# A change to a kernel

A Trainium2 kernel in raw Bass. Each change is traced through the code before it is run; then its result is given, and at the end why.

## The inputs

From the reference program:

~~~python
D_MODEL = 2048
BATCH = 1
SEQ = 256
DEPTH = 1
DEC_BATCH = 8
DEC_SEQ = 8
PAST_LEN = 2048
PAGE_SIZE = 128
MIX_WIDTH = D_MODEL
LRU_WIDTH = MIX_WIDTH // 2
LRU_HEADS = 8
LRU_BLOCK = LRU_WIDTH // LRU_HEADS
CONV_W = 4
LRU_C = 8.0
ATTN_WIDTH = MIX_WIDTH - LRU_WIDTH
HEAD_DIM = 128
N_HEADS = ATTN_WIDTH // HEAD_DIM
N_KV_HEADS = 2
GROUP = N_HEADS // N_KV_HEADS
WINDOW = 128
ROPE_THETA = 10000.0
D_FF = 5504
N_MOD = 9
EPS = 1e-6
NEG = -1e30
IN_SPLITS = (LRU_WIDTH, 2 * LRU_WIDTH, 2 * LRU_WIDTH + N_HEADS * HEAD_DIM,
             2 * LRU_WIDTH + (N_HEADS + N_KV_HEADS) * HEAD_DIM)
IN_COLS = 2 * LRU_WIDTH + (N_HEADS + 2 * N_KV_HEADS) * HEAD_DIM
kernel_name = 'hymba_rglru_swa_macaron_step'
_drawn_inputs = setup_inputs
def setup_inputs(seed: int = 0) -> dict:
    key = jax.random.key(seed)
    ks = iter(jax.random.split(key, 40))
    f32 = jnp.float32
    L = DEPTH
    def nrm(shape, scale):
        return jax.random.normal(next(ks), shape, f32) * scale
    u = jax.random.uniform(next(ks), (L, LRU_WIDTH), f32, 0.9, 0.999)
    return {
        'x_prompt': nrm((BATCH, SEQ, D_MODEL), 1.0),
        'x_sample': nrm((DEC_BATCH, DEC_SEQ, D_MODEL), 1.0),
        'c_prompt': nrm((BATCH, D_MODEL), 1.0),
        'c_sample': nrm((DEC_BATCH, D_MODEL), 1.0),
        'state_conv': nrm((L, DEC_BATCH, CONV_W - 1, LRU_WIDTH), 1.0),
        'state_lru': nrm((L, DEC_BATCH, LRU_WIDTH), 0.5),
        'cache_k_win': nrm((L, DEC_BATCH, WINDOW, N_KV_HEADS, HEAD_DIM), 1.0),
        'cache_v_win': nrm((L, DEC_BATCH, WINDOW, N_KV_HEADS, HEAD_DIM), 1.0),
        'ada_w': nrm((L, D_MODEL, N_MOD * D_MODEL), 0.5 * D_MODEL ** -0.5),
        'ada_b': nrm((L, N_MOD * D_MODEL), 0.02),
        'norm_ffn1': 1.0 + nrm((L, D_MODEL), 0.05),
        'norm_mix': 1.0 + nrm((L, D_MODEL), 0.05),
        'norm_ffn2': 1.0 + nrm((L, D_MODEL), 0.05),
        'ffn1_w_gate': nrm((L, D_MODEL, D_FF), D_MODEL ** -0.5),
        'ffn1_w_up': nrm((L, D_MODEL, D_FF), D_MODEL ** -0.5),
        'ffn1_w_down': nrm((L, D_FF, D_MODEL), D_FF ** -0.5),
        'w_in': nrm((L, D_MODEL, IN_COLS), D_MODEL ** -0.5),
        'conv_w': nrm((L, CONV_W, LRU_WIDTH), CONV_W ** -0.5),
        'conv_b': nrm((L, LRU_WIDTH), 0.02),
        'lru_w_a': nrm((L, LRU_HEADS, LRU_BLOCK, LRU_BLOCK), LRU_BLOCK ** -0.5),
        'lru_b_a': nrm((L, LRU_HEADS, LRU_BLOCK), 0.02),
        'lru_w_x': nrm((L, LRU_HEADS, LRU_BLOCK, LRU_BLOCK), LRU_BLOCK ** -0.5),
        'lru_b_x': nrm((L, LRU_HEADS, LRU_BLOCK), 0.02),
        'lru_lambda': jnp.log(u) - jnp.log1p(-u),
        'attn_sinks': nrm((L, N_HEADS), 1.0),
        'w_out': nrm((L, MIX_WIDTH, D_MODEL), MIX_WIDTH ** -0.5),
        'ffn2_w_gate': nrm((L, D_MODEL, D_FF), D_MODEL ** -0.5),
        'ffn2_w_up': nrm((L, D_MODEL, D_FF), D_MODEL ** -0.5),
        'ffn2_w_down': nrm((L, D_FF, D_MODEL), D_FF ** -0.5),
        'norm_final': 1.0 + nrm((D_MODEL,), 0.05),
    }
def setup_inputs(seed=0):
    import zlib
    import numpy as np
    out = dict(_drawn_inputs(seed))
    spreads = {}
    factors = {'norm_ffn1': 7.835, 'norm_ffn2': 7.506, 'lru_b_a': 8.0, 'lru_b_x': 8.0, 'attn_sinks': 8.0}
    for name, (base, spread) in spreads.items():
        noise = np.random.default_rng([zlib.crc32(name.encode()), seed]).standard_normal(out[name].shape)
        drawn = base * np.exp(spread * noise) if base else spread * noise
        out[name] = __import__('jax').numpy.asarray(drawn.astype(out[name].dtype))
    for name, factor in factors.items():
        out[name] = (out[name] * factor).astype(out[name].dtype)
    return out
~~~

## The kernel

This version passes the check below. Parts that the changes do not touch are left out, as marked.

~~~python
from contextlib import ExitStack
import concourse.bass as bass
from concourse import mybir
ALU = mybir.AluOpType
ACT = mybir.ActivationFunctionType
AX = mybir.AxisListType
F32 = mybir.dt.float32
F32R = mybir.dt.float32r
P = 128
D = 2048
KB = D // P
SEQ = 256
NB = 8
DS = 8
SAMP = NB * DS
T = SEQ + SAMP
NC_ = NB + 1
D_FF = 5504
FB = D_FF // P
CB = 8
CHUNKS = FB // CB
# ... lines 22 to 26 left out
NKV = 2
GRP = NH // NKV
WIN = 128
N_MOD = 9
EPS = 1e-6
# ... lines 32 to 39 left out
ACC = 4
# ... lines 41 to 51 left out
U_MIX = U_F1 + CHUNKS * CH_U + TAIL_U
G_MIX = G_C1 + (CHUNKS - 1) * CH_G + TAIL_G
# ... lines 54 to 58 left out
U_END = U_F2 + CHUNKS * CH_U + TAIL_U
ACT_FREED = 4 * LH
X_OUT = (CHUNKS + 1) * KB
X_F2 = X_OUT + KB
H_BASE = (0, KB, 3 * KB)
Q = KB // 4
# ... lines 65 to 67 left out
SUMMED = (0, KB, 2 * KB - 1, 3 * KB - 2)
SET_UP = 2
def mixer_plan():
    order = [(24 + kv, "k", kv, 0) for kv in range(NKV)] + [(26 + kv, "v", kv, 0) for kv in range(NKV)]
    for kv in range(NKV):
        order += [(16 + GRP * kv + h, "q", kv, h) for h in range(GRP)]
        for h in range(GRP):
            order += [(GRP * kv + h, "x", kv, h), (LH + GRP * kv + h, "y", kv, h)]
    groups, freed, by = [], [], {"V": G_MIX, "A": 0}
    for _, kind, _, _ in order:
        groups.append(G_MIX + len(freed))
        for _ in range(3 if kind == "y" else 1):
            who = "A" if kind in "xy" else "V"
            by[who] += 1
# ... lines 82 to 87 stand in the diff
C_SCONV = C_ADAB + N_MOD * KB
C_SLRU = C_SCONV + NB * 3 * LH
N_PRM = C_SLRU + NB * LH
INS = ['x_prompt', 'x_sample', 'c_prompt', 'c_sample', 'state_conv', 'state_lru', 'cache_k_win', 'cache_v_win',
       'ada_w', 'ada_b', 'norm_ffn1', 'norm_mix', 'norm_ffn2', 'ffn1_w_gate', 'ffn1_w_up', 'ffn1_w_down',
       'w_in', 'conv_w', 'conv_b', 'lru_w_a', 'lru_b_a', 'lru_w_x', 'lru_b_x', 'lru_lambda', 'attn_sinks',
       'w_out', 'ffn2_w_gate', 'ffn2_w_up', 'ffn2_w_down', 'norm_final', 'identity', 'tables']
OUTS = [('y_prompt', (1, SEQ, D)), ('y_sample', (NB, DS, D)),
# ... lines 96 to 99 left out
def build(nc, io):
    ctx = ExitStack()
    with ctx:
        def sb(name, shape, dt=F32):
            return ctx.enter_context(nc.sbuf_tensor(name, shape, dt))
        def sem(name):
            return ctx.enter_context(nc.semaphore(name))
# ... lines 107 to 116 left out
        ones = sb("ones", [P, P])[:, :]
        c_t = sb("c_t", [P, KB, 32])
        small = sb("small", [P, 96])
        with nc.sbuf_tensor("a_hi", [P, CB, T], F32R) as a_hi, nc.sbuf_tensor("a_lo", [P, CB, T], F32R) as a_lo:
            pass
# ... lines 122 to 132 left out
        at = 2 * CB * T
        silu_g, at = carve(at, 2, T)
        prod, at = carve(at, 2, T)
        xn, at = carve(at, 3, T)
        h_samp, at = carve(at, KB, SAMP)
        mod_row, at = carve(at, 256)
        rstd, at = carve(at, T)
        ln_ms = rms_t = rstd
        sum_sq, at = carve(at, T)
        sq, at = carve(at, 2, T)
        mod_raw_2, ffn_end = carve(at, MODS // 2, UNIT)
        part, _ = carve(0, 2, CB, T)
        x_tok, _ = carve(0, 3, D)
        c_tok, _ = carve(3 * D, D)
        prm_tok, _ = carve(ffn_end, 5, P)
        y_tok, _ = carve(0, 3, D)
        mix, at = carve(0, KB, T)
        k_t, at = carve(at, NKV, T)
        swapped, at = carve(at, T)
        ck_t, at = carve(at, NB, P)
        q_p, at = carve(at, GRP, SEQ)
        q_s, at = carve(at, NB, GRP, DS)
        tok, at = carve(at, 5, NKV, P)
        score, at = carve(at, 3 * P)
        probs_t, at = carve(at, 3 * P)
        rope_c, rope_s = score[:, 0:T], probs_t[:, 0:T]
        v_t, _ = carve(at, NKV, T)
        xb_p, at = carve(at, 3 + SEQ)
        xb_s, at = carve(at, NB, 3 + DS)
        xc2, at = carve(at, 2, T)
        yf, at = carve(at, T)
        gel, at = carve(at, T)
        th_r, at = carve(at, T)
        th_x, at = carve(at, T)
        root = th_r
        a_p, at = carve(at, SEQ)
        a_s, at = carve(at, NB, 1 + DS)
        u_p, at = carve(at, SEQ)
        u_s, at = carve(at, NB, 1 + DS)
        hs_p, at = carve(at, SEQ)
        hs_s, at = carve(at, NB, 1 + DS)
        st, at = carve(at, 288)
        at = early = max(at, ffn_end)
        tables, at = carve(at, 2 * 3 * P + 4 + 2 * T)
        ck_tok, at = carve(at, NB, P)
        cv_tok, at = carve(at, NB, P)
        w_a, at = carve(at, GRP, P)
        w_x, at = carve(at, GRP, P)
        assert at <= 18500, at
        mask_p = tables[:, 0:3 * P]
        mask_s = [tables[:, 3 * P + (P + SAMP) * b:3 * P + (P + SAMP) * (b + 1)] for b in range(2)]
# ... lines 184 to 196 left out
        sp_e = small[:, 50:58]
        sp_q = small[:, 58:66]
        sp_s = small[:, 66:74]
        sink_pick = small[:, 74:78]
# ... lines 201 to 206 stand in the diff
        B_SCORE, B_PT, B_TOK, B_O = 4, 5, 6, 7
        landed = [sem(f"landed{i}") for i in range(RAW)]
        mod_landed = [sem(f"mod_landed{i}") for i in range(MODS)]
        mod_used = sem("mod_used")
        hi_done = sem("hi_done")
        lo_done = sem("lo_done")
        unit_done = sem("unit_done")
        dve_freed = sem("dve_freed")
        act_freed = sem("act_freed")
        c_in, prm_in, ident_in, x_in, tables_in = map(sem, ("c_in", "prm_in", "ident_in", "x_in", "tables_in"))
        ck_in, cv_in, gates_in, sinks_in = map(sem, ("ck_in", "cv_in", "gates_in", "sinks_in"))
        set_up = sem("set_up")
        prod_ready = sem("prod_ready")
        c_silu, c_turned, prm_turned, c_ready, prm_ready = map(sem, ("c_silu", "c_turned", "prm_turned", "c_ready", "prm_ready"))
        x_turned = sem("x_turned")
        mod_row_ready = sem("mod_row_ready")
        mod_turned = sem("mod_turned")
        mod_half = sem("mod_half")
        mod_done = sem("mod_done")
        x_done = sem("x_done")
        squared = sem("squared")
        summed = sem("summed")
        ms_ready, rms_ready, rstd_ready = sem("ms_ready"), sem("rms_ready"), sem("rstd_ready")
        samp_scaled = sem("samp_scaled")
        scale_ready = sem("scale_ready")
        xn_ready, h_hi_ready, h_ready = map(sem, ("xn_ready", "h_hi_ready", "h_ready"))
        samp_ready, samp_hi_ready, samp_lo_ready = map(sem, ("samp_ready", "samp_hi_ready", "samp_lo_ready"))
        silu_ready, a_hi_ready, a_ready = map(sem, ("silu_ready", "a_hi_ready", "a_ready"))
        swapped_ready, rope_done, tok_turned, tok_ready, tok_stored = map(
            sem, ("swapped_ready", "rope_done", "tok_turned", "tok_ready", "tok_stored"))
        ck_turned, ck_ready = sem("ck_turned"), sem("ck_ready")
        scored, masked, maxed, exp_done, probs_ready, pt_turned, pt_copied, o_ready, o_copied = map(
            sem, ("scored", "masked", "maxed", "exp_done", "probs_ready", "pt_turned", "pt_copied", "o_ready", "o_copied"))
        xc_ready, gates_ready, gate_acts, gel_z, gel_t, lru_done, state_saved = map(
# ... lines 241 to 247 stand in the diff
        stored = sem("stored")
        cache_stored, state_stored = sem("cache_stored"), sem("state_stored")
        def plus(n, turns, per):
            return n if turns is None else turns * per + n
# ... lines 252 to 259 left out
        def bank(g):
            return acc[g % ACC]
        def sample(v):
            return v[:, SEQ:T].rearrange("p (b s) -> p b s", s=DS)
# ... lines 264 to 271 left out
        def _(sp):
            def load(u, turns, src, shape=(HB, P)):
                if u >= RAW or turns is not None:
                    sp.wait_ge(lo_done, plus(u - RAW + 1, turns, RAW))
                dst = raw_slot(u)[:, 0:shape[0] * shape[1]].rearrange("p (k n) -> p k n", n=shape[1])
                sp.dma_start(dst, src).then_inc(landed[u % RAW], 16)
# ... lines 278 to 280 left out
            def mod_load(n, place, group):
                if not isinstance(group, int) or group > 0:
                    sp.wait_ge(mod_used, group * MODS + (n + 1 - MODS))
                dst = mod_slot(n).rearrange("p (k n) -> p k n", n=512)
                sp.dma_start(dst, ada[:, 2 * n:2 * n + 2, bass.ds(place * 512, 512)]).then_inc(mod_landed[n], 16)
# ... lines 286 to 347 left out
            for t in range(2):
                sp.dma_start(x_tok[:, t, :], io['x_prompt'][0, t * P:(t + 1) * P, :]).then_inc(x_in, 16)
            sp.dma_start(x_tok[0:SAMP, 2, :], io['x_sample'].rearrange("b s n -> (b s) n")).then_inc(x_in, 16)
# ... lines 351 to 357 left out
            for q in range(QUARTERS):
                u = 8 * q + 8
                for i, (group, first) in enumerate(((3, 0), (3, 4), (4, 0), (4, 4))):
# ... lines 361 to 363 left out
            for i, (group, first) in enumerate(((11, 0), (11, 4), (12, 0), (12, 4))):
# ... lines 365 to 370 left out
            for n, (w, half) in enumerate(SIDE_BY_SIDE):
                columns(U_MIX + n, None, w_in, half, MIX_ORDER[w] * P)
            for n, col in list(enumerate(MIX_ORDER))[2:]:
                for half in range(2):
                    columns(U_MIX + 2 * n + half, None, w_in, half, col * P)
                if n == 12:
                    sp.wait_ge(tok_ready, NKV)
                    sp.dma_start(io['v_prompt'][0, 0], tok[:, 1]).then_inc(tok_stored, 16)
                    sp.dma_start(io['k_prompt'][0, 0], tok[:, 3]).then_inc(tok_stored, 16)
                    for b in range(NB):
                        rows = slice(b * DS, (b + 1) * DS)
                        sp.dma_start(io['v_sample'][0, b, WIN - DS:], tok[rows, 2]).then_inc(tok_stored, 16)
                        sp.dma_start(io['k_sample'][0, b, WIN - DS:], tok[rows, 4]).then_inc(tok_stored, 16)
            w_out = blocks(io['w_out'][0])
            for i in range(4):
                for half in range(2):
                    for m in range(4):
                        columns(U_OUT + 8 * i + 4 * half + m, None, w_out, 1 - half, (4 * i + m) * P)
# ... lines 389 to 399 stand in the diff
            sp.wait_ge(state_stored, 5 * 16)
        @block.tensor
        def _(pe):
            mm = nc.tensor.matmul
            def turn(out, in_, n):
                return nc.tensor.transpose(out, in_, ident[0:n, 0:n])
            def arrive(u, turns):
                pe.wait_ge(lo_done, plus(u + 1, turns, RAW))
            def free_bank(g, gturns, freed_before=0):
                if g - ACC - freed_before >= 0 or gturns is not None:
                    pe.wait_ge(dve_freed, plus(g - ACC + 1 - freed_before, gturns, ACC))
            def products(out, u, j, cols, col, r_hi, r_lo, first, last):
                w_hi = hi_slot(u)[:, j * cols + col:j * cols + col + P]
                w_lo = lo_slot(u)[:, j * cols + col:j * cols + col + P]
                mm(out, w_hi, r_hi, start=first, stop=False)
                mm(out, w_hi, r_lo, start=False, stop=False)
                return mm(out, w_lo, r_hi, start=False, stop=last)
            def mod_unit(part, group):
# ... lines 418 to 420 left out
                for j in range(2):
                    for h in range(2):
                        rows = slice(32 * (2 * j + h), 32 * (2 * j + h + 1))
                        last = mm(psum[rows, B_MOD, 0:256], c_t[:, 2 * part + j, :],
                                  mod_slot(part)[:, j * 512 + h * 256:j * 512 + (h + 1) * 256], start=(part == 0), stop=(part == 7))
                last.then_inc(mod_used, 1)
            def mod_turn(group):
# ... lines 428 to 430 left out
                for j in range(2):
                    last = turn(psum[:, B_MODT, j * P:(j + 1) * P], mod_row[:, j * P:(j + 1) * P], P)
# ... lines 433 to 438 left out
            def turn_parameters():
# ... lines 440 to 442 left out
                turn(psum[:, B_MODT, 0:16], prm_tok[0:16, 4, :], 16).then_inc(prm_turned, 1)
            def turn_x(k):
                if k >= ACC:
                    pe.wait_ge(dve_freed, k - ACC + 1)
                for t in range(2):
                    turn(bank(k)[:, t * P:(t + 1) * P], x_tok[:, t, k * P:(k + 1) * P], P)
                turn(bank(k)[:, SEQ:T], x_tok[0:SAMP, 2, k * P:(k + 1) * P], SAMP).then_inc(x_turned, 1)
            def sum_of_squares(n):
                if n == 0:
                    pe.wait_ge(summed, KB)
                    mm(psum[:, B_NORM, 0:T], ones, sum_sq, start=True, stop=True).then_inc(ms_ready, 1)
                else:
                    pe.wait_ge(summed, SUMMED[n] + KB - 1)
                    mm(psum[:, B_NORM, 0:T], ones, sum_sq, start=True, stop=False)
                    pe.wait_ge(squared, n * KB + KB)
                    mm(psum[:, B_NORM, 0:T], ones, sq[:, (KB - 1) % 2, :], start=False, stop=True).then_inc(ms_ready, 1)
# ... lines 459 to 603 left out
            def mix_free_bank(n):
                g = MIX_GROUP[n]
                freed_sem, count = MIX_FREED[g - ACC - G_MIX] if g - ACC >= G_MIX else ("V", g - ACC + 1)
                pe.wait_ge(dve_freed if freed_sem == "V" else act_freed, count)
# ... lines 608 to 692 left out
            def gates(kv, h, n):
# ... lines 694 to 697 left out
                for k, w in enumerate((w_a, w_x)):
                    g = MIX_GROUP[n] + 1 + k
                    freed_sem, count = MIX_FREED[g - ACC - G_MIX]
                    pe.wait_ge(dve_freed if freed_sem == "V" else act_freed, count)
# ... lines 702 to 727 left out
            with pe.Fori(0, 4) as i:
                for half in range(2):
                    for m in range(4):
                        u = U_OUT + 4 * half + m
                        arrive(u, i * 2)
                        if half == 0:
                            pe.wait_ge(act_freed, ACT_FREED - ACC + m + 1)
# ... lines 735 to 740 left out
                        last.then_inc(unit_done, 1)
            pe.wait_ge(state_saved, LH)
            for t in range(2):
                turn(psum[:, B_SCORE, t * P:(t + 1) * P], st[:, t * P:(t + 1) * P], P)
# ... lines 745 to 759 stand in the diff
            chained = [0]
            def chain(instruction):
                chained[0] += 1
                instruction.then_inc(act_chain, 1)
                act.wait_ge(act_chain, chained[0])
            def split(u, turns=None):
                n = unit_floats(u)
                act.wait_ge(landed[u % RAW], plus(16 * (u // RAW + 1), turns, 16))
                run(hi_slot(u)[:, 0:n], raw_slot(u)[:, 0:n], ACT.Copy).then_inc(hi_done, 1)
            def finished(u, turns=None):
                act.wait_ge(unit_done, plus(u + 1, turns, RAW))
            def copy_mod():
                run(mod_row, psum[:, B_MOD, 0:256], ACT.Copy).then_inc(mod_row_ready, 1)
# ... lines 773 to 777 left out
            def square(m, n, ready, count):
                act.wait_ge(ready, count)
                if n * KB + m >= 2:
                    act.wait_ge(summed, SUMMED[n] + m - 1)
                run(sq[:, m % 2, :], x[:, m, :], ACT.Square).then_inc(squared, 1)
            def rms(n):
                run(warm, eps, ACT.Sqrt)
                act.wait_ge(ms_ready, n + 1)
                run(rms_t, psum[:, B_NORM, 0:T], ACT.Sqrt, bias=eps, scale=1.0 / D).then_inc(rms_ready, 1)
            def modulate(n, sh, first, end):
                for k in range(first, end):
                    act.wait_ge(xn_ready, n * KB + k + 1)
                    run(h_hi[:, k, 0:SEQ], xn[:, k % 3, 0:SEQ], ACT.Identity,
                        bias=mod[:, KB * sh + k, 0:1]).then_inc(h_hi_ready, 1)
                    if k % Q == 0:
                        act.wait_ge(samp_ready, n * 4 + k // Q + 1)
                        run(h_hi[:, k:k + Q, SEQ:T], h_samp[:, k:k + Q, :], ACT.Copy).then_inc(samp_hi_ready, 1)
# ... lines 795 to 806 left out
            run(rstd, ln_ms, ACT.Exp, scale=-0.5).then_inc(rstd_ready, 1)
# ... lines 808 to 810 left out
            for q in range(QUARTERS):
                for i in range(8):
# ... lines 813 to 819 left out
                    if u == 1:
                        act.wait_ge(sp_ready, 1)
                        run(sp_e, sp_e, ACT.Exp, scale=-1.0).then_inc(sp_exp, 1)
# ... lines 823 to 827 left out
            def ffn(u0, g0, x0, norm, with_mod):
# ... lines 829 to 839 left out
                def down_eight(u, turns, group):
                    if group is not None:
# ... lines 842 to 867 left out
                def last_down(u, group):
                    if group is not None:
                        copy_group(group)
                    for n in range(KB):
                        finished(u)
# ... lines 873 to 878 stand in the diff
                        if n in (2, 6, 12):
                            copy_group(10 + n // 6)
                        finished(u0 + CB * 4 + n)
                        split(u0 + CB * 4 + n + SPLIT)
                    with act.Fori(1, 4) as c:
# ... lines 884 to 896 left out
            rms(1)
            modulate(1, 3, 0, KB)
            def evacuate(n):
                kind, kv, h = MIX_KIND[n]
                src = bank(MIX_GROUP[n])
                head = GRP * kv + h
                if kind in "kq":
# ... lines 904 to 906 left out
                    run(swapped[0:64, :], src[64:128, :], ACT.Copy)
                    run(swapped[64:128, :], src[0:64, :], ACT.Copy).then_inc(swapped_ready, 1)
                if kind == "x":
# ... lines 910 to 912 left out
                    run(xb_s[:, :, 3:3 + DS], sample(src), ACT.Copy).then_inc(act_freed, 1)
                if kind == "y":
# ... lines 915 to 917 left out
                    run(gel, src, ACT.Square).then_inc(act_freed, 1)
            def gate_functions(kv, h, n):
# ... lines 920 to 923 left out
                run(th_r, bank(MIX_GROUP[n] + 1), ACT.Tanh, scale=0.5, bias=half_ba[:, head:head + 1]).then_inc(act_freed, 1)
                run(th_x, bank(MIX_GROUP[n] + 2), ACT.Tanh, scale=0.5, bias=half_bx[:, head:head + 1]).then_inc(act_freed, 1)
# ... lines 926 to 930 left out
                run(root, root, ACT.Sqrt, scale=-0.25).then_inc(gate_acts, 1)
            def gelu_tanh(head):
                act.wait_ge(gel_z, head + 1)
                run(gel, gel, ACT.Tanh, scale=GELU_C).then_inc(gel_t, 1)
            def copy_cached_keys(kv, half):
                act.wait_ge(ck_turned, 2 * kv + half + 1)
                run(ck_t[:, 4 * half:4 * half + 4, :], psum[:, B_PT, :].rearrange("p (b n) -> p b n", n=P),
                    ACT.Copy).then_inc(ck_ready, 1)
            def copy_probs(kv, t):
                act.wait_ge(pt_turned, 6 * kv + t + 1)
                if t < GRP:
                    run(probs_t, psum[:, B_PT, 0:3 * P], ACT.Copy).then_inc(pt_copied, 1)
                else:
                    run(probs_t[:, 0:P], psum[:, B_PT, 0:P], ACT.Copy)
                    run(probs_t[0:SAMP, P:2 * P], psum[0:SAMP, B_PT, P:2 * P], ACT.Copy).then_inc(pt_copied, 1)
            def copy_values(kv, t):
                act.wait_ge(o_ready, 6 * kv + t + 1)
                if t < GRP:
                    run(mix[:, LH + GRP * kv + t, 0:SEQ], psum[:, B_O, 0:SEQ], ACT.Copy).then_inc(o_copied, 1)
                else:
                    for g in range(GRP):
                        src = psum[:, B_O, 0:P].rearrange("p (b g s) -> p g b s", g=GRP, s=DS)[:, g]
# ... lines 953 to 955 left out
            def exponents(kv, t):
                act.wait_ge(maxed, 6 * kv + t + 1)
                if t < GRP:
# ... lines 959 to 961 left out
                    run(sink_e[:, 0:2], neg_top[:, 0:2], ACT.Exp, bias=sinks[:, head:head + 1]).then_inc(exp_done, 1)
                else:
                    run(score[:, 0:P + SAMP], score[:, 0:P + SAMP], ACT.Exp, bias=neg_top[:, 0:1], accum_out=den[:, 0:1])
                    run(sink_e[:, 0:1], neg_top[:, 0:1], ACT.Exp, bias=sink_s[:, kv:kv + 1]).then_inc(exp_done, 1)
# ... lines 966 to 972 left out
            def operand(first, end):
                for k in range(first, end):
                    if k < LH:
                        act.wait_ge(lru_done, k + 1)
                    run(h_hi[:, k, :], mix[:, k, :], ACT.Copy).then_inc(h_hi_ready, 1)
# ... lines 978 to 1004 left out
            with act.Fori(0, 4) as i:
                for n in range(8):
                    finished(U_OUT + n, i * 2)
                    split(U_OUT + n + SPLIT, i * 2)
                    if n >= 4:
                        m = n - 4
                        act.wait_ge(x_done, i * 4 + X_OUT + m + 1)
                        act.wait_ge(summed, i * 4 + SUMMED[2] + m - 1)
                        run(sq[:, m % 2, :], x[:, bass.ds(i * 4 + m, 1), :].rearrange("p a n -> p (a n)"),
                            ACT.Square).then_inc(squared, 1)
            rms(2)
            modulate(2, 6, 0, KB)
            act.wait_ge(st_turned, 1)
# ... lines 1018 to 1029 stand in the diff
            chained = [0]
            def chain(instruction):
                chained[0] += 1
                instruction.then_inc(dve_chain, 1)
                dve.wait_ge(dve_chain, chained[0])
# ... lines 1035 to 1041 left out
            def add_mod(group, place=None):
                place = group if place is None else place
                at = mod[:, bass.ds(place * 4, 4), :].rearrange("p (h c) n -> p h c n", c=2)
                src = psum[:, B_MODT, 0:2 * P].rearrange("p (c j h n) -> p j h c n", c=2, j=2, h=2)[:, :, :, :, 0:NC_]
                bias = prm[:, bass.ds(place * 4 + C_ADAB, 4)].rearrange("p (h c) -> p h c", c=2)
                bias = bias.unsqueeze(3).broadcast_to((P, 2, 2, NC_))
                dve.wait_ge(mod_turned, group + 1)
                v.tensor_tensor(at, src[:, 0], bias, ALU.add).then_inc(mod_half, 1)
                dve.wait_ge(mod_half, group + 1)
                v.tensor_tensor(at, at, src[:, 1], ALU.add).then_inc(mod_done, 1)
            dve.wait_ge(c_turned, 1)
            src = psum[:, 5, 0:NC_ * KB].rearrange("p (k c) -> p k c", c=NC_)
            v.memset(c_t[:, :, NC_:32], 0.0)
            v.tensor_copy(c_t[:, :, 0:NC_], src).then_inc(c_ready, 1)
            def scale(n, vector, k0, blocks, groups):
# ... lines 1057 to 1059 left out
                v.scalar_tensor_tensor(out=at, in0=at, scalar=1.0, in1=w, op0=ALU.add, op1=ALU.mult).then_inc(scale_ready, 1)
            def normed(n, sc, k):
                dve.wait_ge(rstd_ready, n + 1)
                dve.wait_ge(scale_ready, k // Q + 1 if n == 0 else 4 + n)
                if k >= 3:
                    dve.wait_ge(h_ready, H_BASE[n] + k - 2)
                v.scalar_tensor_tensor(out=xn[:, k % 3, 0:SEQ], in0=x[:, k, 0:SEQ], scalar=mod[:, KB * sc + k, 0:1],
                                       in1=rstd[:, 0:SEQ], op0=ALU.mult, op1=ALU.mult).then_inc(xn_ready, 1)
            def lo_part(n, sh, k):
                if k % Q == 0:
                    dve.wait_ge(samp_hi_ready, n * 4 + k // Q + 1)
                    v.tensor_tensor(h_lo[:, k:k + Q, SEQ:T], h_samp[:, k:k + Q, :], h_hi[:, k:k + Q, SEQ:T],
                                    ALU.subtract).then_inc(samp_lo_ready, 1)
                    dve.wait_ge(samp_lo_ready, n * 4 + k // Q + 1)
                dve.wait_ge(h_hi_ready, H_BASE[n] + k + 1)
                v.scalar_tensor_tensor(out=h_lo[:, k, 0:SEQ], in0=xn[:, k % 3, 0:SEQ], scalar=mod[:, KB * sh + k, 0:1],
                                       in1=h_hi[:, k, 0:SEQ], op0=ALU.add, op1=ALU.subtract).then_inc(h_ready, 1)
            def samples(n, sh, q):
# ... lines 1078 to 1080 left out
                dve.wait_ge(samp_scaled, (n - 1) * 4 + q + 1)
                chain(v.tensor_tensor(part_q, part_q, rstd[:, SEQ:T].unsqueeze(1).broadcast_to((P, Q, SAMP)), ALU.mult))
                v.tensor_tensor(out, out, mod[:, KB * sh + k:KB * sh + k + Q, 1:NC_].unsqueeze(3).broadcast_to((P, Q, NB, DS)),
                                ALU.add).then_inc(samp_ready, 1)
            def reciprocal(n):
                dve.wait_ge(rms_ready, n)
                v.reciprocal(rstd, rms_t).then_inc(rstd_ready, 1)
# ... lines 1088 to 1099 left out
            def parameters():
# ... lines 1101 to 1103 left out
                v.tensor_copy(prm[:, C_SCONV:N_PRM], psum[:, B_NORM, 2 * P:4 * P]).then_inc(prm_ready, 1)
# ... lines 1105 to 1136 left out
            for q in range(QUARTERS):
                for i in range(8):
                    u = 8 * q + i
                    g = G_F1 + 2 * u
                    src = psum[:, g % ACC:g % ACC + 2, 0:T]
# ... lines 1142 to 1168 left out
            def update(m, g, vector, before):
                gate = mod[:, bass.ds(m + KB * vector, 1), :].rearrange("p a c -> p (a c)")
                xm = x[:, bass.ds(m, 1), :].rearrange("p a n -> p (a n)")
                src = bank(g)
# ... lines 1173 to 1265 left out
            def evacuate(n):
                kind, kv, h = MIX_KIND[n]
                src = bank(MIX_GROUP[n])
# ... lines 1269 to 1329 left out
            def copy_tokens(kv):
                dve.wait_ge(tok_turned, kv + 1)
                src = psum[:, B_TOK, :]
# ... lines 1333 to 1337 left out
            def softmax_head(kv, t):
# ... lines 1339 to 1341 left out
                v.scalar_tensor_tensor(out=score[:, 0:n], in0=psum[:, B_SCORE, 0:n], scalar=SCALE, in1=mask,
                                       op0=ALU.mult, op1=ALU.add).then_inc(masked, 1)
# ... lines 1344 to 1384 left out
            def operand(first, end):
                for k in range(first, end):
# ... lines 1387 to 1408 left out
            with dve.Fori(0, 4) as i:
                for n in range(8):
                    finished(U_OUT + n, i * 2)
                    if n >= 4:
                        update(i * 4 + n - 4, G_OUT + n - 4, 5, plus(G_OUT + n - 4 - ACT_FREED, i, ACC))
# ... lines 1414 to 1426 stand in the diff
            chained = [0]
            def chain(instruction):
                chained[0] += 1
                instruction.then_inc(pool_chain, 1)
                pool.wait_ge(pool_chain, chained[0])
            g.memset(ones, 1.0).then_inc(set_up, 1)
            g.memset(eps, EPS).then_inc(set_up, 1)
# ... lines 1434 to 1452 left out
            def load_cached_keys(kv):
                src = io['cache_k_win'][0, :, :, kv, :].rearrange("b s d -> s b d")
                pool.dma_start(ck_tok, src).then_inc(ck_in, 16)
            def load_cached_values(kv):
                src = io['cache_v_win'][0, :, :, kv, :].rearrange("b s d -> s b d")
                pool.dma_start(cv_tok, src).then_inc(cv_in, 16)
            def load_gates(kv):
# ... lines 1460 to 1466 stand in the diff
                        if n:
                            pool.wait_ge(ms_ready, n)
                        g.tensor_copy(sum_sq, sq[:, 0, :]).then_inc(summed, 1)
# ... lines 1470 to 1476 stand in the diff
                k = q * Q
                out = h_samp[:, k:k + Q, :].rearrange("p k (b s) -> p k b s", s=DS)
                return g.tensor_tensor(out, x[:, k:k + Q, SEQ:T].rearrange("p k (b s) -> p k b s", s=DS), vec(sc, k), ALU.mult)
            def samples(sc, sh):
                for q in range(4):
                    pool.wait_ge(scale_ready, q + 1)
                    k = q * Q
                    out = h_samp[:, k:k + Q, :].rearrange("p k (b s) -> p k b s", s=DS)
                    chain(scaled_samples(sc, q))
                    if q == 0:
                        pool.wait_ge(rstd_ready, 1)
                    chain(g.tensor_tensor(h_samp[:, k:k + Q, :], h_samp[:, k:k + Q, :],
                                          rstd[:, SEQ:T].unsqueeze(1).broadcast_to((P, Q, SAMP)), ALU.mult))
# ... lines 1490 to 1502 stand in the diff
            pool.dma_start(tables, io['tables']).then_inc(tables_in, 16)
            pool.wait_ge(mod_used, 16 * MODS)
            load_cached_keys(0)
            pool.wait_ge(mod_used, 18 * MODS)
# ... lines 1507 to 1509 left out
            for n, (new, old) in enumerate((('k_sample', 'cache_k_win'), ('v_sample', 'cache_v_win'))):
# ... lines 1511 to 1525 left out
            def save_state(head):
                pool.wait_ge(lru_done, head + 1)
                g.tensor_copy(new_lru_s[:, :, head], hs_s[:, :, DS])
                g.tensor_copy(new_lru_p[:, head:head + 1], hs_p[:, SEQ - 1:SEQ]).then_inc(state_saved, 1)
            for head in range(LH):
# ... lines 1531 to 1535 left out
                chain(g.tensor_scalar(gel, gel, 0.044715, 1.0, ALU.mult, ALU.add))
                g.tensor_tensor(gel, gel, yf, ALU.mult).then_inc(gel_z, 1)
                pool.wait_ge(gel_t, head + 1)
                chain(g.tensor_scalar(gel, gel, 1.0, None, ALU.add))
# ... lines 1540 to 1549 left out
            squares_and_samples(2, 7)
            pool.wait_ge(st_copied, 1)
            conv_rows = io['conv_sample'][0].rearrange("b j (k n) -> (b j k) n", n=P)
            pool.dma_start(conv_rows[0:P], prm[:, 0:P]).then_inc(state_stored, 16)
            pool.dma_start(conv_rows[P:192], prm[0:64, P:2 * P]).then_inc(state_stored, 16)
# ... lines 1555 to 1562 stand in the diff
    t = np.zeros((P, 6 * P + 4 + 2 * T), np.float32)
    t[:, 0:P] = np.where(j[:, :P] <= i, 0, never)
    t[:, P:3 * P] = np.where((j <= P + i) & (j >= i), 0, never)
    step, seq = i % DS, i // (GRP * DS)
    new = np.arange(SAMP)[None, :]
    for half in range(2):
        m = t[:, 3 * P + (P + SAMP) * half:3 * P + (P + SAMP) * (half + 1)]
# ... lines 1570 to 1572 left out
    pos = np.concatenate([np.arange(SEQ), np.tile(PAST + np.arange(DS), NB)]).astype(np.float32)
# ... lines 1574 to 1579 left out
def kernel(**inputs):
# ... lines 1581 to 1585 left out
    arrays, io = {}, {}
    for name in INS:
        a = np.ascontiguousarray(data[name])
        arrays[f"in_{name}"] = a
        io[name] = nc.dram_tensor(f"in_{name}", a.shape, mybir.dt.from_np(a.dtype), kind="ExternalInput").ap()
    for name, shape in OUTS:
        io[name] = nc.dram_tensor(f"out_{name}", shape, F32, kind="ExternalOutput").ap()
    build(nc, io)
    r = run_bass_kernel_spmd(nc, [arrays], core_ids=[0])
    return tuple(r.results[0][f"out_{name}"] for name, _ in OUTS)
~~~

## The check

Each version is built for the chip and then run in the instruction-level simulator with its race detector on. The run must end, and the outputs must be finite and agree with the reference within bounds. A version can fail by a data race, a semaphore race, a deadlock, NaN or inf, wrong values, a read of memory that it has not written, or a refusal by the build. The simulator fills memory that was never written with NaN and refuses most reads of bytes that still belong to an earlier tile. The race detector takes semaphore waits and drains, with what follows from them, as order. Queue order serves between TensorE's matmuls and transposes, except in the row-tile case below; on another engine it does not order a compute instruction's write after an earlier compute instruction's read, whatever the distance. It also counts as data races, when nothing orders them, two engines on one PSUM bank and 32-partition quadrant, reads included; two matmuls from different row tiles of one tiling mode into one bank and quadrant; and two Pool instructions in which different Q7 cores both read or both write the same 16 partitions, the cores being counted from each operand's start partition. A wait on an engine's compute instruction covers its earlier compute instructions. Most reads of SBUF or PSUM bytes last written under another tensor's name are refused, padding included.

## Change 1, to the kernel above

~~~diff
--- before.py
+++ after.py
@@ -82,6 +82,17 @@
             freed.append((who, by[who]))
     return [o[0] for o in order], [o[1:] for o in order], groups, freed
 MIX_ORDER, MIX_KIND, MIX_GROUP, MIX_FREED = mixer_plan()
+def tail_plan():
+    order = [(0, 1, 2) if q % 2 == 0 else (1, 0, 2) for q in range(4)]
+    places, by, done = {}, {"A": 0, "V": 0}, {}
+    for q in range(4):
+        for i, t in enumerate(order[q]):
+            who = "A" if (3 * q + i) % 2 == 0 else "V"
+            by[who] += 1
+            done[q, t] = (who, by[who])
+            places[q, t] = (4, 5, 6, 0, 1, 2, 3)[(3 * q + i) % 7]
+    return order, places, done
+Y_ORDER, Y_BANK, Y_DONE = tail_plan()
 PRM_DMAS = 14
 TOK_DMAS = 2 + 2 * NB
 C_NORM, C_CW, C_CB, C_BA, C_BX, C_LAM, C_ADAB = 0, 64, 96, 104, 112, 120, 128
@@ -201,6 +212,7 @@
         eps = small[:, 78:79]
         warm = small[:, 79:80]
         final_norm = small[:, 80:96]
+        rstd_tok, ms_tok = sp_e[:, 0:3], sp_q[:, 0:3]
         psum = ctx.enter_context(nc.psum_tensor("ps", [P, 8, 512], F32))
         acc = [psum[:, b, 0:T] for b in range(ACC)]
         B_MOD, B_MODT, B_NORM = 4, 6, 7
@@ -241,7 +253,8 @@
             sem, ("xc_ready", "gates_ready", "gate_acts", "gel_z", "gel_t", "lru_done", "state_saved"))
         gelu_ready = sem("gelu_ready")
         xb_state = sem("xb_state")
-        xn_y, y_turned, y_copied = sem("xn_y"), sem("y_turned"), sem("y_copied")
+        xg_ready, y_turned, y_copied, y_copied_2 = sem("xg_ready"), sem("y_turned"), sem("y_copied"), sem("y_copied_2")
+        tok_ms, tok_part, tok_rms, tok_rstd = sem("tok_ms"), sem("tok_part"), sem("tok_rms"), sem("tok_rstd")
         st_turned, st_copied = sem("st_turned"), sem("st_copied")
         sp_ready, sp_exp = sem("sp_ready"), sem("sp_exp")
         act_chain, dve_chain, pool_chain = sem("act_chain"), sem("dve_chain"), sem("pool_chain")
@@ -389,11 +402,14 @@
             ffn(U_F2, io['ffn2_w_gate'][0], io['ffn2_w_up'][0], io['ffn2_w_down'][0], False)
             ys = io['y_sample'].rearrange("b s n -> (b s) n")
             for q in range(4):
-                sp.wait_ge(y_copied, 4 * (q + 1))
                 cols = slice(4 * q * P, 4 * (q + 1) * P)
-                for t in range(2):
-                    sp.dma_start(io['y_prompt'][0, t * P:(t + 1) * P, cols], y_tok[:, t, cols]).then_inc(stored, 16)
-                sp.dma_start(ys[:, cols], y_tok[0:SAMP, 2, cols]).then_inc(stored, 16)
+                for t in Y_ORDER[q]:
+                    who, count = Y_DONE[q, t]
+                    sp.wait_ge(y_copied if who == "A" else y_copied_2, count)
+                    if t < 2:
+                        sp.dma_start(io['y_prompt'][0, t * P:(t + 1) * P, cols], y_tok[:, t, cols]).then_inc(stored, 16)
+                    else:
+                        sp.dma_start(ys[:, cols], y_tok[0:SAMP, 2, cols]).then_inc(stored, 16)
             sp.wait_ge(stored, 12 * 16)
             sp.wait_ge(tok_stored, TOK_DMAS * 16)
             sp.wait_ge(cache_stored, 2 * 16)
@@ -745,15 +761,34 @@
             turn(psum[0:32, B_SCORE, 2 * P:3 * P], st[:, 2 * P:2 * P + 32], P).then_inc(st_turned, 1)
             sum_of_squares(2)
             ffn(U_F2, G_F2, 3 * KB, FB, ACT_FREED, False)
-            sum_of_squares(3)
-            for k in range(KB):
-                pe.wait_ge(xn_y, k + 1)
-                if k >= 2:
-                    pe.wait_ge(y_copied, k - 1)
-                out = psum[:, 4 + k % 2, :]
-                for t in range(2):
-                    turn(out[:, t * P:(t + 1) * P], xn[:, k % 3, t * P:(t + 1) * P], P)
-                turn(out[0:SAMP, 2 * P:3 * P], xn[:, k % 3, SEQ:T], P).then_inc(y_turned, 1)
+            def turn_y(q):
+                for i, t in enumerate(Y_ORDER[q]):
+                    n = 3 * q + i
+                    rows = P if t < 2 else SAMP
+                    out = psum[0:rows, Y_BANK[q, t], :]
+                    if n == 3:
+                        pe.wait_ge(x_done, X_F2 + (CHUNKS + 1) * KB)
+                    if n >= 7:
+                        who, count = Y_DONE[(n - 7) // 3, Y_ORDER[(n - 7) // 3][(n - 7) % 3]]
+                        pe.wait_ge(y_copied if who == "A" else y_copied_2, count)
+                    for m in range(4):
+                        k = 4 * q + m
+                        pe.wait_ge(xg_ready, k + 1)
+                        last = turn(out[:, m * P:(m + 1) * P], x[:, k, t * P:t * P + rows], P)
+                    last.then_inc(y_turned, 1)
+            def token_sums(src, at):
+                for t in range(3):
+                    rows = P if t < 2 else SAMP
+                    last = mm(psum[0:rows, B_NORM, at + t:at + t + 1], src[:, t * P:t * P + rows], ones[:, 0:1],
+                              start=True, stop=True)
+                last.then_inc(tok_ms, 1)
+            turn_y(0)
+            pe.wait_ge(summed, SUMMED[3] + KB - 1)
+            token_sums(sum_sq, 0)
+            pe.wait_ge(squared, 3 * KB + KB)
+            token_sums(sq[:, (KB - 1) % 2, :], 3)
+            for q in range(1, 4):
+                turn_y(q)
         @block.scalar
         def _(act):
             run = nc.scalar.activation
@@ -873,6 +908,8 @@
                         if u + SPLIT < U_END:
                             split(u + SPLIT)
                         square(n, norm, x_done, x0 + CHUNKS * KB + n + 1)
+                        if norm == 3:
+                            run(x[:, n, :], x[:, n, :], ACT.Copy, scale=final_norm[:, n:n + 1]).then_inc(xg_ready, 1)
                         u += 1
                 if with_mod:
                     for n in range(KB):
@@ -1018,12 +1055,22 @@
             run(prm[:, 0:2 * P], psum[:, B_SCORE, 0:2 * P], ACT.Copy)
             run(prm[0:32, 2 * P:3 * P], psum[0:32, B_SCORE, 2 * P:3 * P], ACT.Copy).then_inc(st_copied, 1)
             ffn(U_F2, G_F2, X_F2, 3, False)
-            rms(3)
-            for k in range(KB):
-                act.wait_ge(y_turned, k + 1)
-                src = psum[:, 4 + k % 2, :]
-                run(y_tok[:, 0:2, k * P:(k + 1) * P], src[:, 0:2 * P].rearrange("p (t n) -> p t n", n=P), ACT.Copy)
-                run(y_tok[0:SAMP, 2, k * P:(k + 1) * P], src[0:SAMP, 2 * P:3 * P], ACT.Copy).then_inc(y_copied, 1)
+            run(warm, eps, ACT.Sqrt)
+            act.wait_ge(tok_part, 2)
+            act.wait_ge(tok_ms, 2)
+            for t in range(3):
+                rows = P if t < 2 else SAMP
+                last = run(rstd_tok[0:rows, t:t + 1], psum[0:rows, B_NORM, 3 + t:4 + t], ACT.Sqrt, bias=ms_tok[0:rows, t:t + 1],
+                           scale=1.0 / D)
+            last.then_inc(tok_rms, 1)
+            act.wait_ge(tok_rstd, 1)
+            for q in range(4):
+                for i, t in enumerate(Y_ORDER[q]):
+                    if Y_DONE[q, t][0] == "A":
+                        act.wait_ge(y_turned, 3 * q + i + 1)
+                        rows = P if t < 2 else SAMP
+                        run(y_tok[0:rows, t, 4 * q * P:4 * (q + 1) * P], psum[0:rows, Y_BANK[q, t], :], ACT.Copy,
+                            scale=rstd_tok[0:rows, t:t + 1]).then_inc(y_copied, 1)
         @block.vector
         def _(dve):
             v = nc.vector
@@ -1414,13 +1461,20 @@
                     split(U_OUT + n + SPLIT, i * 2)
             modulate(2, 7, 6, 0, KB)
             ffn(U_F2, G_F2, FB, 8, ACT_FREED, False)
-            reciprocal(3)
-            dve.wait_ge(rstd_ready, 4)
-            for k in range(KB):
-                if k >= 3:
-                    dve.wait_ge(y_turned, k - 2)
-                v.scalar_tensor_tensor(out=xn[:, k % 3, :], in0=x[:, k, :], scalar=final_norm[:, k:k + 1], in1=rstd,
-                                       op0=ALU.mult, op1=ALU.mult).then_inc(xn_y, 1)
+            dve.wait_ge(tok_ms, 1)
+            v.tensor_scalar(ms_tok[:, 0:2], psum[:, B_NORM, 0:2], 1.0 / D, EPS, ALU.mult, ALU.add).then_inc(tok_part, 1)
+            v.tensor_scalar(ms_tok[0:SAMP, 2:3], psum[0:SAMP, B_NORM, 2:3], 1.0 / D, EPS, ALU.mult, ALU.add).then_inc(tok_part, 1)
+            dve.wait_ge(tok_rms, 1)
+            v.reciprocal(rstd_tok[:, 0:2], rstd_tok[:, 0:2])
+            v.reciprocal(rstd_tok[0:SAMP, 2:3], rstd_tok[0:SAMP, 2:3]).then_inc(tok_rstd, 1)
+            dve.wait_ge(tok_rstd, 1)
+            for q in range(4):
+                for i, t in enumerate(Y_ORDER[q]):
+                    if Y_DONE[q, t][0] == "V":
+                        dve.wait_ge(y_turned, 3 * q + i + 1)
+                        rows = P if t < 2 else SAMP
+                        v.tensor_scalar(y_tok[0:rows, t, 4 * q * P:4 * (q + 1) * P], psum[0:rows, Y_BANK[q, t], :],
+                                        rstd_tok[0:rows, t:t + 1], None, ALU.mult).then_inc(y_copied_2, 1)
         @block.gpsimd
         def _(pool):
             g = nc.gpsimd
@@ -1460,7 +1514,7 @@
                 heads = slice(GRP * kv, GRP * (kv + 1))
                 pool.dma_start(w_a, io['lru_w_a'][0, heads].rearrange("h i j -> i h j")).then_inc(gates_in, 16)
                 pool.dma_start(w_x, io['lru_w_x'][0, heads].rearrange("h i j -> i h j")).then_inc(gates_in, 16)
-            def add_squares(n, end):
+            def add_squares(n, end, sc=None):
                 for m in range(end):
                     pool.wait_ge(squared, n * KB + m + 1)
                     if m == 0:
@@ -1470,7 +1524,8 @@
                     else:
                         pool.wait_ge(summed, SUMMED[n] + m)
                         g.tensor_tensor(sum_sq, sum_sq, sq[:, m % 2, :], ALU.add).then_inc(summed, 1)
-                    yield m
+                    if sc is not None and m % Q == Q - 1:
+                        scaled_samples(sc, m // Q).then_inc(samp_scaled, 1)
             def vec(at, k):
                 return mod[:, KB * at + k:KB * at + k + Q, 1:NC_].unsqueeze(3).broadcast_to((P, Q, NB, DS))
             def scaled_samples(sc, q):
@@ -1490,13 +1545,10 @@
                     g.tensor_tensor(out, out, vec(sh, k), ALU.add).then_inc(samp_ready, 1)
             def squares_and_samples(n, sc):
                 pool.wait_ge(scale_ready, 4 + n)
-                for m in add_squares(n, KB - 1):
-                    if m % Q == Q - 1:
-                        scaled_samples(sc, m // Q).then_inc(samp_scaled, 1)
+                add_squares(n, KB - 1, sc)
                 pool.wait_ge(squared, n * KB + KB)
                 scaled_samples(sc, Q - 1).then_inc(samp_scaled, 1)
-            for _ in add_squares(0, KB):
-                pass
+            add_squares(0, KB)
             samples(1, 0)
             pool.wait_ge(mod_used, 14 * MODS)
             pool.dma_start(sinks, io['attn_sinks'].broadcast_to((P, NH))).then_inc(sinks_in, 16)
@@ -1555,8 +1607,7 @@
             pool.dma_start(io['lru_sample'][0].rearrange("b (k n) -> (b k) n", n=P), prm[64:P, P:2 * P]).then_inc(state_stored, 16)
             pool.dma_start(io['conv_prompt'][0, 0].rearrange("j (k n) -> (j k) n", n=P), prm[0:24, 2 * P:3 * P]).then_inc(state_stored, 16)
             pool.dma_start(io['lru_prompt'][0].rearrange("a (k n) -> (a k) n", n=P), prm[24:32, 2 * P:3 * P]).then_inc(state_stored, 16)
-            for _ in add_squares(3, KB - 1):
-                pass
+            add_squares(3, KB - 1)
 def shape_constants(np):
     i, j = np.arange(P)[:, None], np.arange(2 * P)[None, :]
     never = np.float32(-1e30)
~~~

### Trace

1. Hunks in order.
- `tail_plan`: `Y_ORDER`, `Y_BANK` (n = 3q+i mapped to banks 4,5,6,0,1,2,3,4,5,6,0,1), `Y_DONE` (even n on ACT, odd n on DVE).
- `rstd_tok`, `ms_tok`: views of `small[:, 50:53]` and `small[:, 58:61]`.
- New semaphores `xg_ready`, `y_copied_2`, `tok_ms`, `tok_part`, `tok_rms`, `tok_rstd`; `xn_y` is removed.
- SP: each store waits on `y_copied` or `y_copied_2` per (q, t).
- PE: `sum_of_squares(3)` is removed; `turn_y` transposes `x` into `Y_BANK`; `token_sums` writes bank 7, columns 0..5.
- ACT `last_down`: an in-place scaled Copy of `x[:, n, :]` after `square`, for `norm == 3`.
- ACT tail: Sqrt per token block, scaled copies into `y_tok`.
- DVE tail: `ms_tok`, reciprocals, scaled copies into `y_tok`.
- Pool: `add_squares` turns from generator into plain function, with three call sites.

2. The plan by hand. q=0, order (0,1,2): n=0 A1 bank 4, n=1 V1 bank 5, n=2 A2 bank 6. q=1, order (1,0,2): n=3 V2 bank 0, n=4 A3 bank 1, n=5 V3 bank 2. q=2: n=6 A4 bank 3, n=7 V4 bank 4, n=8 A5 bank 5. q=3: n=9 V5 bank 6, n=10 A6 bank 0, n=11 V6 bank 1. Each engine makes six copies, and no wait asks for more than 6. SP issues 12 stores, matching `stored >= 12 * 16`.

3. The added ACT instruction and its neighbours. For n = 0..15 ACT issues:
- `act.wait_ge(ready, count)` on `x_done`, value `x0 + CHUNKS*KB + n + 1`
- `act.wait_ge(summed, SUMMED[n] + m - 1)`
- `run(sq[:, m % 2, :], x[:, m, :], ACT.Square).then_inc(squared, 1)`
- new: `run(x[:, n, :], x[:, n, :], ACT.Copy, scale=final_norm[:, n:n + 1]).then_inc(xg_ready, 1)`

The Square reads all 320 columns of `x[:, n, :]`, and the next instruction writes the same bytes. Is the write ordered after the read? Both waits come before the Square, and no wait on `squared`, no `chain` and no drain stands between the two instructions. The `summed` wait for block m is 46 + m − 1. With `summed` at 46 after norm 2 (16 + 15 + 15), block m' lifts it to 46 + m' + 1. The wait therefore covers the Square of block m − 2 only: at m=0 the value 45 is already met, at m=7 the value 52 covers block 5, and at m=15 the value 60 covers block 13. The check states that on an engine other than TensorE, queue order does not order a write after an earlier read, whatever the distance. The pair Square(x[:,0]) and Copy(x[:,0]) is unordered on the first trip and on all 16 trips, on every schedule. This is a data race in SBUF.

4. Is the instruction buildable, so that the run reaches it? It is an activation Copy with a `[128,1]` pointer scale. The Trainium skill, "ScalarE activation tables: per-element evaluation and per-set limits", says scale and bias come as immediates or per-partition SBUF pointers whichever table is read. It also notes that Copy gets its own operand handling in the back end, without stating a limit on scale. `final_norm` is a float32 slice of `small` and was already read as a pointer by the removed DVE line; its writer is left out. The printed lines show no illegal operand, and a refusal remains a minor risk only.

5. The Copy against other users of `x`. DVE's last `update` of block n is covered by the `x_done` wait in `square`. PE reads `x[:, k]` after `pe.wait_ge(xg_ready, k + 1)`, which follows the Copy. Pool's `add_squares(3, KB - 1)` has `sc=None` and reads only `sq` and `sum_sq`, not `x`. These three are ordered, which leaves the Square as the only unordered partner.

6. PE transposes. `turn(out[:, m*P:(m+1)*P], x[:, k, t*P:t*P+rows], P)` for t=2 takes a 128×64 input to a 64×128 output, the same shape as the removed sample transpose. Four of them fill 512 columns, one bank, with float32 operands and no accumulation. Banks 0..3 are the `acc` banks that DVE reads in `update`; at n=3 PE waits `x_done >= X_F2 + 6*16`. With CHUNKS = 43 // 8 = 5, X_OUT = 96 and X_F2 = 112, that is 208. The last `square` waits 112 + 80 + 16 = 208, so the count is reached and covers the last update. For reuse, n=7 waits on the copy of n=0 (A1, bank 4), n=9 on n=2 (A2, bank 6), n=11 on n=4 (A3, bank 1); each wait frees the right bank. Earlier readers of banks 4 and 5 are on ACT, and the `xg_ready` wait on a later ACT instruction covers them. Bank 6 was read by DVE in `add_mod`, ahead of the updates that `xg_ready` follows through `x_done`.

7. Bank 7. PE writes columns 0..2 and increments `tok_ms` to 1. It then waits only `squared >= 64` and writes columns 3..5. DVE waits `tok_ms >= 1` and reads `psum[:, B_NORM, 0:2]` and `psum[0:SAMP, B_NORM, 2:3]`. Does anything keep the second `token_sums` apart from these DVE reads? PE never waits on `tok_part`, and DVE waits for 1, not 2. The Trainium skill, "PSUM — Partial Sum Buffer", says two engines collide on one bank and quadrant even at disjoint columns. This is a second data race, later than the one in step 3. ACT's reads of bank 7 follow `tok_part >= 2` and `tok_ms >= 2`, so those are ordered.

8. The `start=True` matmuls clear the written-bits of bank 7 but not the data, and each column is written once, so columns 0..5 keep their values. The sum is sqrt(sq15/D + (sum_sq/D + EPS)), the full mean square plus EPS. `ones[:, 0:1]` is set at start-up. For t=2 only 64 rows are written and only 64 are read.

9. `rstd_tok` and `ms_tok`. Both are slices of `small`, under one tensor name, and each element is written before its read: `ms_tok` through `tok_part`, `rstd_tok` through `tok_rms`. The last readers of `sp_e` and `sp_q` are left out. The two reciprocals touch disjoint columns, and the wait on `tok_rstd`, on the later one, covers the first for both ACT and DVE.

10. Deadlock. PE's `turn_y(0)` needs `xg_ready` up to 4, then `summed >= 61` (46 + 15, reached) and `squared >= 64`. None of these depends on `y_copied`. The n ≥ 7 waits come after both `token_sums`, which release ACT and DVE. The chain has no cycle. Each new semaphore is incremented by one engine only. The removed waits on `ms_ready`, `rms_ready` and `rstd_ready` for norm 3 have no remaining printed user.

11. Pool. `scaled_samples` now runs at m = 3, 7, 11 inside `add_squares`, at the point of the old `yield`, so the instruction stream is unchanged. The name is resolved at call time, after its definition.

12. Weighing. The first fault is the in-place Copy of `x[:, 0, :]` directly behind the Square that reads it, with no wait between them; it occurs on every schedule in the last down projection of the second FFN. The PE write against the DVE read on bank 7 comes later and is of the same kind. A build refusal of the scaled Copy is not supported by the printed lines. The forecast is a data race.

Verdict before the run: it fails with a data race (chance of passing: 3 in 100).

### Result

The version failed with a data race.

~~~text
PsumBankConflict: PSUM bank conflict (core 0): DVE READ(ps) and the earlier PE WRITE(ps) both use PSUM bank 7, partitions 0-31, and nothing orders them: the earlier instruction is PE instruction #15968 and engine DVE is only synchronized with PE instructions through #15966.
Prior Instruction I-10288 :  PE Matmult out=[dt.float32@ps_set+3588:[[4096, 128], [1, 1]]] in=[dt.float32@ones_set:[[128, 128], [1, 1]], dt.float32@work_set+9728:[[18500, 128], [1, 128]]] start_tensor_calc=True stop_tensor_calc=True tile_size=(128, 128) tile_position=(0, 0) 
Current Instruction I-15519 : DVE TensorScalarPtr wait:S[tok_ms]>=1 out=[dt.float32@small_set+58:[[96, 128], [1, 2]]] in=[dt.float32@ps_set+3584:[[4096, 128], [1, 2]], 0.00048828125, 0.000001] op0=AluOpType.mult reverse0=False op1=AluOpType.add reverse1=False apply_transpose=False is_tensor_scalar_addr=False is_scalar_tensor_tensor=False is_tensor_tensor_scan=False negate_second_output=False  update:S[tok_part]++1
~~~

## Trying a fix

Step 7 found this: PE #15968 is the second `token_sums`, t=1, column 4 (3588 − 3584); DVE's `tok_ms >= 1` reaches only #15966. PE must wait for both `tok_part` increments. The unordered read and write of step 3 also gets a wait, on `squared`.

~~~diff
--- before.py
+++ after.py
@@ -787,4 +787,5 @@
             token_sums(sum_sq, 0)
             pe.wait_ge(squared, 3 * KB + KB)
+            pe.wait_ge(tok_part, 2)
             token_sums(sq[:, (KB - 1) % 2, :], 3)
             for q in range(1, 4):
@@ -910,4 +911,5 @@
                         square(n, norm, x_done, x0 + CHUNKS * KB + n + 1)
                         if norm == 3:
+                            act.wait_ge(squared, norm * KB + n + 1)
                             run(x[:, n, :], x[:, n, :], ACT.Copy, scale=final_norm[:, n:n + 1]).then_inc(xg_ready, 1)
                         u += 1
~~~

Both DVE reads of bank 7 now precede PE's writes of columns 3 to 5. They need only the first sums, already issued, so no cycle forms. `squared` reaches 49 to 64 in step with n, each count raised by the Square just issued. The remaining risk is a fault further on that the first one hid, perhaps in reused `small` columns or in `y_tok` over older work bytes whose users are partly left out. A pass is likely. Chance of passing: 85 in 100.

The patched version passed the check.

The run confirms that `pe.wait_ge(tok_part, 2)` removes the reported conflict; the patched version was not run on a chip. It gives up the overlap of the second sums with DVE's bank 7 reads. The wait on `squared` is more order than the check asked for: the failing run had passed at least 15 of those 16 pairs, so "unordered read and write of step 3" names no fault found. No run tested either wait alone.

## Why change 1 failed

The rule comes from the check, and the Trainium skill, "PSUM — Partial Sum Buffer", agrees: two engines on one bank and quadrant collide even at disjoint columns. On a chip an overlap raises a collision error and the reader mostly gets wrong data, so the harm is real.

In the original kernel both matmuls of `sum_of_squares` preceded the single `ms_ready` increment that the reader waited on.

The trace in hindsight. The trace ranked a wrong cause first. Step 7 found the reported conflict exactly but placed it second. The run does not bear out step 3's "This is a data race in SBUF" and step 12's "The first fault is the in-place Copy": the second sums wait for `squared` ≥ 64, so by then ACT had issued all 16 Squares and at least 15 of the Copies between them, and none was reported. Step 5's "which leaves the Square as the only unordered partner" is likewise not borne out by a report, though no wait or drain stands between the two. Why the detector accepts the pair is not printed, and the patched version orders it anyway, so its pass settles nothing about it.

Step 4's doubt is settled: the scaled Copy builds. Step 6's "Earlier readers of banks 4 and 5 are on ACT" is false, since DVE's `softmax_head` reads `B_SCORE`, bank 4, and its copy into `c_t` reads bank 5. Both reads come before the DVE updates that `xg_ready` follows through `x_done`, so no conflict arises from them.

To carry over. When a change splits a result over two matmul batches in one PSUM bank and releases a reader after the first, check whether the second batch can overlap that read: disjoint columns of one bank and quadrant do not keep two engines apart.
